# A change to a kernel

A Trainium2 kernel in raw Bass. Each change is traced through the code before it is run; then its result is given, and at the end why.

## The inputs

From the reference program:

~~~python
D_MODEL = 1024
BATCH = 1
SEQ = 512
DEPTH = 2
GRID_W = 64
CTX_LEN = 256
HEAD_DIM = 64
N_MIXERS = 4
GROUP_HEADS = D_MODEL // (N_MIXERS * HEAD_DIM)
GROUP_WIDTH = GROUP_HEADS * HEAD_DIM
KV_HEADS = GROUP_HEADS // 2
KV_WIDTH = KV_HEADS * HEAD_DIM
Q_BLOCK = 128
WINDOW = 128
ROPE_THETA = 10000.0
GLA_DK = HEAD_DIM // 2
GLA_KW = GROUP_HEADS * GLA_DK
GLA_GATE_RANK = 16
GLA_GATE_TAU = 16.0
GLA_CHUNK = 64
MLSTM_CHUNK = 64
D_FF = 4 * D_MODEL
N_MOD = 6
EPS = 1e-6
NEG = -1e30
IN_SPLITS = (GROUP_WIDTH, KV_WIDTH, KV_WIDTH,
             GROUP_WIDTH, KV_WIDTH, KV_WIDTH,
             GLA_KW, GLA_KW, GROUP_WIDTH, GROUP_WIDTH, 2 * GLA_GATE_RANK,
             GROUP_WIDTH, GROUP_WIDTH, GROUP_WIDTH, GROUP_WIDTH,
             2 * GROUP_HEADS, 2 * GROUP_HEADS)
IN_WIDTH = sum(IN_SPLITS)
kernel_name = 'hybrid_parallel_heads_dit_block'
_drawn_inputs = setup_inputs
def setup_inputs(seed: int = 0) -> dict:
    key = jax.random.key(seed)
    ks = jax.random.split(key, 24)
    f32 = jnp.float32
    nrm = lambda k, shape, s: jax.random.normal(k, shape, f32) * s
    D = D_MODEL
    return {
        'x': nrm(ks[0], (BATCH, SEQ, D), 1.0),
        'c': nrm(ks[1], (BATCH, D), 1.0),
        'ctx': nrm(ks[2], (BATCH, CTX_LEN, D), 1.0),
        'c_ctx': nrm(ks[3], (D,), 1.0),
        'w_mod': nrm(ks[4], (DEPTH, D, N_MOD * D), 0.5 * D ** -0.5),
        'b_mod': nrm(ks[5], (DEPTH, N_MOD * D), 0.02),
        'g_norm1': 1.0 + nrm(ks[6], (DEPTH, D), 0.02),
        'g_norm2': 1.0 + nrm(ks[7], (DEPTH, D), 0.02),
        'w_in': nrm(ks[8], (DEPTH, D, IN_WIDTH), D ** -0.5),
        'g_q_a': 1.0 + nrm(ks[9], (DEPTH, HEAD_DIM), 0.02),
        'g_k_a': 1.0 + nrm(ks[10], (DEPTH, HEAD_DIM), 0.02),
        'g_q_b': 1.0 + nrm(ks[11], (DEPTH, HEAD_DIM), 0.02),
        'g_k_b': 1.0 + nrm(ks[12], (DEPTH, HEAD_DIM), 0.02),
        'sink_b': nrm(ks[13], (DEPTH, GROUP_HEADS), 0.5),
        'w_gla_gate': nrm(ks[14], (DEPTH, 2, GLA_GATE_RANK, GLA_KW), GLA_GATE_RANK ** -0.5),
        'b_gla_gate': nrm(ks[15], (DEPTH, 2, GLA_KW), 0.1),
        'g_gla_out': 1.0 + nrm(ks[16], (DEPTH, HEAD_DIM), 0.02),
        'b_mlstm_i': nrm(ks[17], (DEPTH, 2, GROUP_HEADS), 0.1),
        'b_mlstm_f': 3.0 + nrm(ks[18], (DEPTH, 2, GROUP_HEADS), 0.5),
        'g_mlstm_out': 1.0 + nrm(ks[19], (DEPTH, HEAD_DIM), 0.02),
        'w_out': nrm(ks[20], (DEPTH, D, D), D ** -0.5),
        'w_mlp1': nrm(ks[21], (DEPTH, D, D_FF), D ** -0.5),
        'w_mlp2': nrm(ks[22], (DEPTH, D_FF, D), D_FF ** -0.5),
    }
def setup_inputs(seed=0):
    import zlib
    import numpy as np
    out = dict(_drawn_inputs(seed))
    spreads = {}
    factors = {'g_norm1': 6.718,
     'g_norm2': 4.381,
     'g_q_a': 8.0,
     'g_k_a': 8.0,
     'g_q_b': 8.0,
     'g_k_b': 8.0,
     'sink_b': 8.0,
     'b_gla_gate': 8.0,
     'g_gla_out': 8.0,
     'b_mlstm_i': 64.0,
     'g_mlstm_out': 64.0}
    for name, (base, spread) in spreads.items():
        noise = np.random.default_rng([zlib.crc32(name.encode()), seed]).standard_normal(out[name].shape)
        drawn = base * np.exp(spread * noise) if base else spread * noise
        out[name] = __import__('jax').numpy.asarray(drawn.astype(out[name].dtype))
    for name, factor in factors.items():
        out[name] = (out[name] * factor).astype(out[name].dtype)
    return out
~~~

## The kernel

This version passes the check below. Parts that the changes do not touch are left out, as marked.

~~~python
import numpy as np
import concourse.bass as bass
from concourse import mybir
F32 = mybir.dt.float32
F32R = mybir.dt.float32r
BF16 = mybir.dt.bfloat16
U8 = mybir.dt.uint8
ALU = mybir.AluOpType
ACT = mybir.ActivationFunctionType
AX_X = mybir.AxisListType.X
P = 128
D_MODEL = 1024
# ... lines 13 to 28 left out
WC = 256
# ... lines 30 to 36 left out
PHASES = 14
# ... lines 38 to 49 left out
A_PHASES = 7
B_SLOTS = 4
Q1_STEPS = 2 * A_PHASES + 2 * B_SLOTS
# ... lines 53 to 92 left out
class Tally:
# ... lines 94 to 99 left out
    def at(self, back):
        v = self.n + back
        return v if self.term is None else self.term + v
    def enter(self, i, per):
        self.start, self.per = self.n, per
        if i is not None:
# ... lines 106 to 110 left out
def build(nc, x_in, ctx_in, w_big, w_mod, vecs, consts, gla_gate, rows, out):
# ... lines 112 to 384 left out
    X1 = 8 + 2 * A_PHASES * QUARTERS + 2 * OUT_SLOTS
# ... lines 386 to 401 left out
    def w_part1(t, P_, c_):
        return chunk(t, c_) if P_ < A_PHASES else t[:, 4 * c_:4 * c_ + 4, :]
# ... lines 404 to 406 left out
    def raw_of1(P_):
        if P_ == 3:
            return s2_buf
        return mlp_raw1[B_TILES[P_ - A_PHASES] if P_ >= A_PHASES else {0: "11", 1: "12", 2: "21", 4: "11", 5: "12", 6: "22"}[P_]]
# ... lines 411 to 434 left out
    with blk:
        @blk.sync
        def _(sp):
# ... lines 438 to 445 left out
            def load_mod(idx, to=raw[1]):
                if mods.term is not None or mods.n > 0:
# ... lines 448 to 492 left out
            for l in range(DEPTH):
                sp.dma_start(rowc[:], rows[l:l + 1, :].to_broadcast([P, rows.shape[1]])).then_inc(sem("lay_landed"), 16)
                sp.dma_start(wg[:], gla_gate[l]).then_inc(sem("lay_landed"), 16)
                w0, d0 = l * PROJ, l * LAYER_SLOTS
                for s in range(IN_SLOTS):
                    for m in range(2):
                        if in_mod(l, s + 1, m) is not None:
# ... lines 500 to 520 left out
                if l == DEPTH - 1:
# ... lines 522 to 542 left out
                    for q in range(QUARTERS):
# ... lines 544 to 567 left out
                        if more:
                            op_load1(2, q + 1, q, 5)
                            op_load1(0, q + 1, q, 6)
                            for s, name in enumerate(B_TILES):
                                sp.wait_ge(sem("mw_lo"), lo1(q, A_PHASES + s, 1))
                                block1(name, q + 1)
                    continue
# ... lines 575 to 591 left out
                def mlp_loads(i, off, first, last):
                    def mod(j):
                        if i is None:
# ... lines 595 to 598 left out
                    def block(name, ahead, part):
                        load_block(name, off + ahead if i is None else (i, off + ahead), part)
# ... lines 601 to 605 left out
                    def op_load(P_, ahead=0):
                        sp.wait_ge(sem("big_done"), bigs.at(2 * op_user_before(P_) + 2 + 2 * PHASES * ahead))
# ... lines 608 to 610 left out
                    def row_pair(r, ahead=0):
                        n = MODS_1 + Q_ROWS // 2 * (off + ahead - 1) + r
                        if r > 0:
                            sp.wait_ge(sem("row_done"), rows_n.at(2 * r))
                        if i is None:
# ... lines 616 to 691 left out
        def _(gp):
# ... lines 693 to 758 left out
            def mlstm(l):
# ... lines 760 to 766 left out
                def add_outputs(s):
                    for d in range(2):
                        if not joins(l, s):
                            continue
# ... lines 771 to 792 left out
        def _(act):
# ... lines 794 to 798 left out
            def split_hi(w, i=None):
# ... lines 800 to 802 left out
                if i is not None:
# ... lines 804 to 889 left out
            def norm(l, which, n_t, x_total, split=None):
# ... lines 891 to 897 left out
                if split is not None:
# ... lines 899 to 1038 left out
            def mod_copy(i):
                act.wait_ge(sem("mod_summed"), i + 1)
                act.wait_ge(sem("mod_used"), FIRST_MODS + i)
                nc.scalar.activation(mod_part[:], bank(7, 256, WC), ACT.Copy).then_inc(sem("mod_copied"), 1)
# ... lines 1043 to 1049 left out
            def in_proj(l):
                scale = {6: GLA_DK ** -0.5, 10: HD ** -0.5, 11: HD ** -0.5}
                pending = None
                for s in range(IN_SLOTS):
                    for m in range(2):
                        q = 4 * s + 2 * m
                        if pending is not None and (s, m) in GROUPS:
                            mod_out(pending)
                            pending = None
                        if s > 0 and in_mod(l, s, m) is not None:
                            pending = MOD_AT.index((s, m))
                            mod_copy(pending)
# ... lines 1062 to 1186 left out
            def high_w1(q, P_, c_):
                if P_ >= A_PHASES + B_SLOTS:
                    q, P_ = q + 1, P_ - A_PHASES - B_SLOTS
                if q >= QUARTERS:
                    return
                r = (q + P_) % 2
                if P_ in (2, 3, 4, 5):
                    act.wait_ge(sem("mw_sum"), SUM1 + 8 * q + {2: (3, 4), 3: (5, 6), 4: (1, 2), 5: (7, 8)}[P_][c_])
                else:
                    name = B_TILES[P_ - A_PHASES] if P_ >= A_PHASES else {0: "11", 1: "12", 6: "22"}[P_]
                    act.wait_ge(tile_landed(name), TILE1 + 32 * q + (32 if P_ >= A_PHASES else 16))
                if P_ >= 2:
                    act.wait_ge(sem("big_done"), big1(q, P_ - 2, c_ if P_ < A_PHASES else 1))
                elif q > 0:
                    act.wait_ge(sem("big_done"), big1(q - 1, A_PHASES + B_SLOTS - 2 + P_, 1))
                else:
                    act.wait_ge(sem("big_done"), slot_done(2 * PROJ - 2 + P_))
                nc.scalar.activation(w_part1(w_hi[r], P_, c_), w_part1(raw_of1(P_), P_, c_), ACT.Copy).then_inc(sem("mw_hi"), 1)
            def high_a1(P_):
                if P_ >= 3:
                    act.wait_ge(sem("big_done"), big1(0, P_ - 3, 1))
                    act.wait_ge(slot_landed(P_ % 3), op_landed1(0, P_ - 3))
                if P_ in (2, 3, 4, 6):
                    act.wait_ge(sem("t_sum"), TSUM1 + {2: 1, 3: 2, 4: 3, 6: 4}[P_])
                    src = t2b1 if P_ in (2, 3) else op_t1[P_ % 3]
                else:
                    act.wait_ge(sem("h_mlp"), T_("hm").n)
                    src = part_of(h_mlp1, 1, int(P_ == 5), SEQ)
                nc.scalar.activation(op_hi1[P_ % 3][:], src[:, :, :], ACT.Copy).then_inc(sem("op_hi"), 1)
            def mlp_quarter1(q):
                def past_sums1(P_, c_):
                    if not 0 <= P_ < A_PHASES:
                        return
                    at = hid_part1(hid1, P_, c_)
                    if P_ in (0, 2, 3):
                        act.wait_ge(sem("big_done"), big1(q, P_, c_))
                        nc.scalar.activation(at, banks_of(P_, c_, HALF1), ACT.Copy).then_inc(sem("kept"), 1)
                        return
                    if P_ == 6:
                        act.wait_ge(sem("big_done"), big1(q, P_, c_))
                    else:
                        act.wait_ge(sem("hid_ev"), EV1 + 6 * q + 2 * PAST_SUMS.index(P_) + c_ + 1)
                    step(nc.scalar.activation(at, banks_of(P_, c_, HALF1) if P_ == 6 else at, ACT.Relu))
                    nc.scalar.activation(hid_part1(hid_hi1, P_, c_), at, ACT.Square)
                    nc.scalar.activation(at, at, ACT.Square).then_inc(sem("hid_sq"), 1)
# ... lines 1232 to 1240 stand in the diff
                    if P_ >= 5:
                        past_sums1(P_, 0)
                    if not (q == 0 and P_ == 0):
                        high_w1(q, P_ + 2, 0)
                    if P_ < 5 and not (q == 0 and P_ == 0):
                        past_sums1(P_, 0)
            landed_n, sums, tsum, hev, xd = Tally(), Tally(), Tally(), Tally(), Tally()
            landed_n.n = 16
            def high_w(P_, c_):
                p, r, part = P_ % 7, P_ % 2, P_ // 7
                if p in (0, 1, 6):
                    name = {0: "11", 1: "12", 6: "22"}[p]
                    act.wait_ge(tile_landed(name), landed_n.at(16 * (part + 1)))
                    src = chunk(mlp_raw[name], c_)
                else:
                    act.wait_ge(sem("mw_sum"), sums.at(8 * part + {2: (3, 4), 3: (5, 7), 4: (1, 2), 5: (6, 8)}[p][c_]))
                    src = chunk(w_sum[r], c_) if p == 3 else chunk(mlp_raw[{2: "21", 4: "11", 5: "12"}[p]], c_)
                act.wait_ge(sem("big_done"), big.at(2 * (P_ - 2) + c_ + 1))
                nc.scalar.activation(chunk(w_hi[r], c_), src, ACT.Copy).then_inc(sem("mw_hi"), 1)
            def high_a(P_, n_t, first):
                h = n_t // 2
                p, part = P_ % 7, P_ // 7
                u = op_user_before(P_)
                act.wait_ge(sem("big_done"), big.at(2 * u + 2))
                if first and 0 <= u < 7:
                    act.wait_ge(slot_landed(buf(u)), 16 + 32 * (u // 3 + 1))
                t0 = 4 if first and part else 0
                src_t = h_mlp if part != 1 else hid
                if p in (2, 4, 6):
                    act.wait_ge(sem("t_sum"), tsum.at(t0 + {2: 1, 4: 3, 6: 4}[p]))
                    src = t2b[:, :, 0:h] if P_ == 2 else op_t[buf(P_)][:, :, 0:h]
                elif p == 3:
                    act.wait_ge(sem("t_sum"), tsum.at(t0 + 2))
                    src = t2b[:, :, 0:h]
                else:
                    if part == 1:
                        act.wait_ge(sem("hid_sq"), T_("hsq").at({0: 2, 1: 8, 5: 4}[p]))
                    elif P_ == 1:
                        act.wait_ge(sem("h_mlp"), T_("hm").n)
                    src = part_of(src_t, int(p > 0), int(p == 5), n_t)
                nc.scalar.activation(op_hi[buf(P_)][:, :, 0:h], src, ACT.Copy).then_inc(sem("op_hi"), 1)
            def mlp_quarter(l, n_t, first, last, norm_next=False):
                h = n_t // 2
                def past_sums(P_, c_):
                    nh, th = {0: (0, 0), 1: (0, 0), 2: (1, 1), 3: (0, 1), 4: (1, 1), 5: (0, 1), 6: (1, 0)}.get(P_, (0, 0))
                    at = hid[:, 4 * nh + 2 * c_:4 * nh + 2 * c_ + 2, th * h:(th + 1) * h]
                    if P_ in (0, 2, 3):
                        act.wait_ge(sem("big_done"), big.at(2 * P_ + c_ + 1))
                        nc.scalar.activation(at, banks_of(P_, c_, h), ACT.Copy).then_inc(sem("kept"), 1)
                    elif P_ in (1, 4, 5, 6):
                        if P_ == 6:
                            act.wait_ge(sem("big_done"), big.at(2 * P_ + c_ + 1))
                        else:
                            act.wait_ge(sem("hid_ev"), hev.at(2 * PAST_SUMS.index(P_) + c_ + 1))
                        step(nc.scalar.activation(at, banks_of(P_, c_, h) if P_ == 6 else at, ACT.Relu))
                        nc.scalar.activation(at, at, ACT.Square).then_inc(sem("hid_sq"), 1)
                sq = [0, 0]
                def square_x(P_, c_):
                    nh, th = LAST_OF_X[P_]
                    act.wait_ge(sem("x_done"), xd.at(2 * (P_ - 7) + c_ + 1))
                    added = sum(max(0, q - 1) for q in sq)
                    to = sqt[c_] if sq[th] else sqa[th]
                    if sq[th]:
                        act.wait_ge(sem("t_sum"), tsum.at(3))
                    if sq[th] and added:
                        act.wait_ge(sem("acc_added"), T_("acc").n + max(1, added - 1))
                    nc.scalar.activation(to, xT[:, 4 * nh + 2 * c_:4 * nh + 2 * c_ + 2, th * h:(th + 1) * h],
# ... lines 1308 to 1327 stand in the diff
                    split_hi(PROJ)
                    square_x(13, 0)
                    square_x(13, 1)
                    rstd(slice(HALF, T), bank(5, 0, HALF))
                    T_("acc").add(5)
            x_total = 0
            for l in range(DEPTH):
                n_t = T if l == 0 else SEQ
                w0 = l * PROJ
                if l == 0:
                    T_("acc").add(TILES)
                    split_hi(0)
                norm(l, 1, T, x_total)
                in_proj(l)
                attention(l)
                mlstm(l)
                finish(l)
                x_total += KD
                big.add(2 * OUT_SLOTS)
                for s in range(OUT_SLOTS):
                    square(2 * s, n_t, x_total)
                    if s < 2:
                        split_hi(w0 + IN_SLOTS + s + 2)
# ... lines 1351 to 1355 left out
                    if s == 2 and l == 1:
                        for c_ in range(2):
                            high_w1(0, 0, c_)
                if l == DEPTH - 1:
                    norm_mlp(l, n_t, lambda P_, c_: high_w1(0, P_, c_), lambda: high_a1(2), lambda c_: keep_sum(
# ... lines 1361 to 1371 left out
                    continue
                norm_mlp(l, n_t, high_w, lambda: high_a(2, n_t, True), lambda c_: keep_sum(
# ... lines 1374 to 1377 left out
                def counted():
                    for t, per in looped:
                        if t is not own:
# ... lines 1381 to 1395 left out
        def _(dve):
# ... lines 1397 to 1431 left out
            def mod_out(s, i=None, src=bank(6, 0, 4)):
                dve.wait_ge(sem("mod_used"), mod_n.at(FIRST_MODS + 1))
                mod_n.add()
                if i is None and s < MODS_L1:
                    a, b = modall[:, 4 * s:4 * s + 4], lvec(0, LV_BMOD + 2 * s, 2)
                elif i is None:
# ... lines 1438 to 1443 left out
            def mod_copy(src=bank(7, 256, WC), ahead=1):
                dve.wait_ge(sem("mod_summed"), sum_n.at(ahead))
                dve.wait_ge(sem("mod_used"), sum_n.at(FIRST_MODS))
                v.tensor_copy(mod_part[:], src).then_inc(sem("mod_copied"), 1)
                sum_n.add()
            m_first = 2 * (MODS_1 - MOD_SLOTS)
            def row_sum(w, c_, m, i=None):
                at = 2 * (MOD_SLOTS * 2 + m)
                to = modall[:, at:at + 1] if i is None else modall[:, bass.ds(i * (2 * Q_ROWS) + at, 1)]
# ... lines 1453 to 1483 left out
            def norm(l, which, n_t):
# ... lines 1485 to 1519 left out
                for k in range(KD):
                    ahead = first and k > 0 and k % 2 == 0
                    if ahead:
# ... lines 1523 to 1530 left out
                    if k >= 1 and not ahead:
# ... lines 1532 to 1538 left out
            def in_proj(l):
                pending = None
                for s in range(IN_SLOTS):
                    for m in range(2):
                        q = 4 * s + 2 * m
                        if pending is not None and (s, m) in GROUPS:
                            mod_out(pending)
                            pending = None
                        if in_mod(l, s, m) is not None and s == 0:
                            pending = in_mod(l, s, m)
                            mod_copy(bank(7, 256 * (1 - m), WC), 2 - m)
                        elif in_mod(l, s, m) is not None:
# ... lines 1551 to 1577 left out
            def gla_step(l, q):
# ... lines 1579 to 1593 left out
                elif q == 13:
# ... lines 1595 to 1597 left out
                    for d in range(2):
                        v.tensor_copy(dex[:, d, :], ends[d])
                        last = v.tensor_tensor(ex[:, d, :].rearrange("p (j t) -> p j t", t=P), bc(ends[d], P),
# ... lines 1601 to 1665 left out
            def states(l, s):
# ... lines 1667 to 1669 left out
                for d in range(2):
                    a, b = ORDER[d][s], ORDER[d][s + 1]
                    last = v.scalar_tensor_tensor(snap[:, d, b, :], snap[:, d, a, :], dex[:, d, a:a + 1],
# ... lines 1673 to 1712 left out
            def mlstm_gates(l, part):
# ... lines 1714 to 1737 left out
                elif part in (2, 3):
                    if part == 2:
                        step(v.tensor_tensor(r1[R, :], gates[R, :], gates[F, :], ALU.subtract))
                    for s in range(TILES // 2 * (part - 2), TILES // 2 * (part - 1)):
# ... lines 1742 to 1749 left out
                        if s < TILES - 1:
                            for d in range(2):
# ... lines 1752 to 1755 left out
                                last = v.tensor_tensor(mp[r, jn:jn + 1], gates[f, e:e + 1], gates[r, e:e + 1], ALU.add)
# ... lines 1757 to 1858 left out
            def mlstm(l):
# ... lines 1860 to 1865 left out
                def state(s):
                    cur_, nxt = s % 2, (s + 1) % 2
                    for d in range(2):
# ... lines 1869 to 1872 left out
                        else:
                            dve.wait_ge(sem("state_ready"), step_n(l, s - 1, d))
                            for p_ in range(2):
                                last = v.scalar_tensor_tensor(
# ... lines 1877 to 1971 left out
            def norm_mlp(l, n_t, first_sums, low_second):
# ... lines 1973 to 1984 left out
                for k in range(KD):
                    scaled(0, k)
                    if k == 6 and l == 0:
                        mod_out(out_mod(0, 6))
                        mod_copy()
# ... lines 1990 to 2007 left out
            def low_w1(q, P_, c_):
                if P_ >= A_PHASES + B_SLOTS:
                    q, P_ = q + 1, P_ - A_PHASES - B_SLOTS
                if q >= QUARTERS:
                    return
                r = (q + P_) % 2
                dve.wait_ge(sem("mw_hi"), lo1(q, P_, c_))
                v.tensor_tensor(w_part1(w_lo[r], P_, c_), w_part1(raw_of1(P_), P_, c_), w_part1(w_hi[r], P_, c_).bitcast(F32),
                                ALU.subtract).then_inc(sem("mw_lo"), 1)
            def low_a1(P_):
                dve.wait_ge(sem("op_hi"), OP1 + 4 + P_)
                src = {2: t2b1, 3: t2b1, 4: op_t1[1], 6: op_t1[0]}.get(P_)
                src = part_of(h_mlp1, 1, int(P_ == 5), SEQ) if src is None else src[:]
                v.tensor_tensor(op_lo1[P_ % 3][:], src, op_hi1[P_ % 3][:].bitcast(F32),
                                ALU.subtract).then_inc(sem("op_lo"), 1)
            def t_sum1(n):
                to = t2b1[:]
                if n > 2:
                    P_ = {3: 4, 4: 6}[n]
                    to = op_t1[P_ % 3][:]
                    if P_ >= 3:
                        dve.wait_ge(sem("big_done"), big1(0, P_ - 3, 1))
                        dve.wait_ge(slot_landed(P_ % 3), op_landed1(0, P_ - 3))
                if n == 1:
                    dve.wait_ge(sem("h_mlp"), T_("hm").n - 4)
                    a, b = part_of(h_mlp1, 0, 1, SEQ), part_of(h_mlp1, 0, 0, SEQ)
                elif n == 2:
                    dve.wait_ge(sem("h_mlp"), T_("hm").n)
                    dve.wait_ge(sem("op_lo"), OP1 + 4 + 2)
                    a, b = part_of(h_mlp1, 1, 1, SEQ), t2b1[:]
                elif n == 3:
                    a, b = part_of(h_mlp1, 1, 1, SEQ), part_of(h_mlp1, 0, 1, SEQ)
                else:
                    dve.wait_ge(sem("t_sum"), TSUM1 + 3)
                    a, b = part_of(h_mlp1, 1, 0, SEQ), t2b1[:]
                v.tensor_tensor(to, a, b, ALU.subtract).then_inc(sem("t_sum"), 1)
# ... lines 2044 to 2048 left out
            def s2_1(q, c_):
                if q > 0:
                    dve.wait_ge(sem("big_done"), big1(q, 0, 0))
                dve.wait_ge(sem("mw_sum"), SUM1 + 8 * q + 2)
                v.tensor_tensor(chunk(s2_buf, c_), chunk(raw22, c_), chunk(mlp_raw1["11"], c_),
                                ALU.subtract).then_inc(sem("mw_sum"), 1)
            def s4_1(q, c_):
                dve.wait_ge(sem("mw_sum"), SUM1 + 8 * q + 5 + c_)
                dve.wait_ge(sem("mw_lo"), lo1(q, 1, c_))
                at = chunk(mlp_raw1["12"], c_)
                v.tensor_tensor(at, at, chunk(s2_buf, c_), ALU.subtract).then_inc(sem("mw_sum"), 1)
# ... lines 2060 to 2062 left out
                dve.wait_ge(tile_landed("21"), TILE1 + 32 * q + 16)
                dve.wait_ge(sem("mw_lo"), lo1(q, 0, c_))
                at = chunk(mlp_raw1["11"], c_)
                v.tensor_tensor(at, at, chunk(raw21, c_), ALU.subtract).then_inc(sem("mw_sum"), 1)
            def mlp_quarter1(q):
                mt = modt[1][:].rearrange("p (m c) -> p m c", c=2)
                def evict1(P_, c_):
                    if P_ not in PAST_SUMS:
                        return
                    dve.wait_ge(sem("big_done"), big1(q, P_, c_))
                    dve.wait_ge(sem("kept"), EV1 + 6 * q + {1: 0, 4: 2, 5: 4}[P_] + c_ + 1)
                    dst = hid_part1(hid1, P_, c_)
                    v.tensor_tensor(dst, banks_of(P_, c_, HALF1), dst, ALU.add).then_inc(sem("hid_ev"), 1)
                def hid_low1(P_, c_):
                    dve.wait_ge(sem("hid_sq"), SQ1 + 8 * q + {1: 0, 4: 2, 5: 4, 6: 6}[P_] + c_ + 1)
                    v.tensor_tensor(hid_part1(hid_lo1, P_, c_), hid_part1(hid1, P_, c_),
                                    hid_part1(hid_hi1, P_, c_).bitcast(F32), ALU.subtract).then_inc(sem("hid_ready"), 1)
                def residual1(g):
                    dve.wait_ge(sem("big_done"), big1(q, A_PHASES + g // 2, g % 2))
                    v.scalar_tensor_tensor(xT[:, g, 0:SEQ], bank(4 + g % 4), mt[:, 40 + g, 0:1], xT[:, g, 0:SEQ],
                                           ALU.mult, ALU.add).then_inc(sem("x_done"), 1)
                for P_ in range(A_PHASES):
# ... lines 2085 to 2110 stand in the diff
                        hid_low1(5, 0)
                        hid_low1(5, 1)
                    if not (q == 0 and P_ == 1):
                        evict1(P_, 0)
# ... lines 2115 to 2121 stand in the diff
                hid_low1(6, 1)
                dve.wait_ge(sem("x_done"), X1 + KD * q)
                for s in range(B_SLOTS):
                    low_w1(q, A_PHASES + s + 1, 0)
                    low_w1(q, A_PHASES + s + 1, 1)
                    if s == B_SLOTS - 1:
                        s3_1(q + 1, 0)
                        s3_1(q + 1, 1)
                    residual1(2 * s)
                    residual1(2 * s + 1)
            def s3(n, c_):
                dve.wait_ge(tile_landed("21"), land.at(16 * (n + 1)))
                dve.wait_ge(sem("mw_lo"), los.at(PHASES * n + c_ + 1))
                at = chunk(raw[0], c_)
                v.tensor_tensor(at, at, chunk(raw21, c_), ALU.subtract).then_inc(sem("mw_sum"), 1)
            def t_sum(l, n_t, part, n, first):
                h = n_t // 2
                src = hid if part else h_mlp
                t0 = 4 if first and part else 0
                if n == 1 and not part:
                    to = t2b[:, :, 0:h]
                elif n != 2:
                    P_ = 7 * part + {1: 2, 3: 4, 4: 6}[n]
# ... lines 2145 to 2159 left out
                elif n == 2:
                    dve.wait_ge(sem("t_sum"), tsum.at(t0 + 1))
# ... lines 2162 to 2164 left out
                else:
                    if part:
                        dve.wait_ge(sem("hid_sq"), hsq.at(8))
                    dve.wait_ge(sem("t_sum"), tsum.at(t0 + 3))
                    a, b = part_of(src, 1, 0, n_t), t2b[:, :, 0:h]
                v.tensor_tensor(to, a, b, ALU.subtract).then_inc(sem("t_sum"), 1)
            def low_w(P_, c_):
                p, r = P_ % 7, P_ % 2
                dve.wait_ge(sem("mw_hi"), his.at(2 * P_ + c_ + 1))
                src = chunk(w_sum[r], c_) if p == 3 else chunk(
                    mlp_raw[{0: "11", 1: "12", 2: "21", 4: "11", 5: "12", 6: "22"}[p]], c_)
                v.tensor_tensor(chunk(w_lo[r], c_), src, chunk(w_hi[r], c_).bitcast(F32),
                                ALU.subtract).then_inc(sem("mw_lo"), 1)
            def low_a(l, n_t, P_, first):
                h = n_t // 2
                p, r = P_ % 7, buf(P_)
                dve.wait_ge(sem("op_hi"), ophi.at(4 + P_ if first else P_ - 6))
                lo = op_lo[r][:, :, 0:h]
                if p in (2, 4, 6) and P_ != 2:
                    src = op_t[r][:, :, 0:h]
                elif p == 3 or P_ == 2:
                    src = t2b[:, :, 0:h]
                else:
                    src = part_of(hid if P_ // 7 == 1 else h_mlp, int(p > 0), int(p == 5), n_t)
                v.tensor_tensor(lo, src, op_hi[r][:, :, 0:h].bitcast(F32),
                                ALU.subtract).then_inc(sem("op_lo"), 1)
# ... lines 2191 to 2195 left out
            def mlp_quarter(l, n_t, i, first, last, norm_next=False):
                h = n_t // 2
                mt = modt[l][:].rearrange("p (m c) -> p m c", c=2)
                def evict(P_, c_):
                    if P_ < 7 and P_ not in PAST_SUMS:
                        return
                    dve.wait_ge(sem("big_done"), big.at(2 * P_ + c_ + 1))
                    if P_ < 7:
                        nh, th, n = {1: (0, 0, 0), 4: (1, 1, 2), 5: (0, 1, 4)}[P_]
                        dst = hid[:, 4 * nh + 2 * c_:4 * nh + 2 * c_ + 2, th * h:(th + 1) * h]
                        dve.wait_ge(sem("kept"), kept.at(n + c_ + 1))
                        v.tensor_tensor(dst, banks_of(P_, c_, h), dst, ALU.add).then_inc(sem("hid_ev"), 1)
                    else:
                        nh, th = {7: (0, 0), 8: (0, 0), 9: (1, 1), 10: (0, 1), 11: (1, 1), 12: (0, 1), 13: (1, 0)}[P_]
                        dve.wait_ge(sem("x_done"), xd.at(2 * (P_ - 7) + c_ - 1))
                        for g in (2 * c_, 2 * c_ + 1):
                            k = 4 * nh + g
                            b = g + (4 if P_ % 7 in Y_PHASES else 0)
                            for c_i, t0, t1_ in x_spans(l, th):
                                ins = v.scalar_tensor_tensor(xT[:, k, t0:t1_], bank(b, t0 - th * h, t1_ - t0),
                                                             mt[:, 40 + k, c_i:c_i + 1], xT[:, k, t0:t1_],
                                                             ALU.mult, ALU.add)
                        ins.then_inc(sem("x_done"), 1)
                def s2_s4(part, c_):
                    dve.wait_ge(sem("big_done"), big.at(PHASES * part + 2 + c_ + 1))
                    dve.wait_ge(sem("mw_sum"), sums.at(8 * part + 2))
                    s2 = chunk(w_sum[1 - part], c_)
                    v.tensor_tensor(s2, chunk(raw22, c_), chunk(raw[0], c_), ALU.subtract).then_inc(sem("mw_sum"), 1)
                    dve.wait_ge(sem("mw_sum"), sums.at(8 * part + (5, 7)[c_]))
                    dve.wait_ge(sem("mw_lo"), los.at(PHASES * part + 2 + c_ + 1))
                    at = chunk(raw[1], c_)
                    v.tensor_tensor(at, at, s2, ALU.subtract).then_inc(sem("mw_sum"), 1)
# ... lines 2228 to 2233 left out
                    added[0] += 1
                def mod_result(j):
                    if isinstance(i, int):
                        mod_out(MLP_MODS + j + Q_MODS * i)
                    else:
                        mod_out(MLP_MODS + j + Q_MODS, i)
                def row_pair(r):
                    dve.wait_ge(sem("row_landed"), rowl.at(16 * (r + 1)))
                    for x in range(2):
                        m = m_first + 2 * r + x
                        if last:
                            row_sum(row_m[:, x, :], row_cm[:], m + Q_ROWS * (QUARTERS - 2))
                        else:
                            row_sum(row_m[:, x, :], row_cm[:], m, i)
                rows = bank(7, 0, WC)
                for P_ in range(PHASES):
                    part, p = P_ // 7, P_ % 7
                    after = P_ + 1 if P_ + 1 < PHASES or not last else None
                    if first and P_ < 2:
                        after = None
                    if P_ >= 1 and not (first and P_ == 2):
                        evict(P_ - 1, 1)
                    if P_ == 8:
# ... lines 2257 to 2282 stand in the diff
                    if norm_next and P_ == 11:
                        add_sq(2, 0, 1)
                    if norm_next and P_ == 13:
# ... lines 2286 to 2292 stand in the diff
                    if P_ == 13:
# ... lines 2294 to 2300 stand in the diff
                if norm_next:
                    add_sq(7, 0, 0)
                    T_("sq").add(8)
                    T_("acc").add(5)
            for l in range(DEPTH):
                n_t = T if l == 0 else SEQ
                if l == 0:
                    for j in range(TILES):
                        tile_sum(j)
                    T_("sq").add(TILES)
                    T_("acc").add(TILES)
                norm(l, 1, T)
                in_proj(l)
                attention(l)
                mlstm(l)
                finish(l)
                dve.wait_ge(sem("x_back"), 16 * (l + 1))
                for k in range(2 * OUT_SLOTS):
                    if 2 <= k < OUT_MODS[l] + 2:
                        mod_copy()
                    if k == 0:
                        dve.wait_ge(sem("mod_out"), mod_n.at(1))
                    residual(l, n_t, k, 16)
                    add_square(k, n_t)
                    if 2 <= k < OUT_MODS[l] + 2:
                        mod_out(out_mod(l, k - 2))
                    if k == 6 and l == 0:
                        for c_ in range(2):
                            low_w(0, c_)
                            s3(0, c_)
                    elif k == 5 and l == 1:
                        for c_ in range(2):
                            low_w1(0, 0, c_)
                            s3_1(0, c_)
                if l == 0:
                    mod_copy()
                if l == DEPTH - 1:
                    def low_second1():
                        low_a1(1)
                        low_w1(0, 1, 0)
                        low_w1(0, 1, 1)
                    ophi.n = OP1
# ... lines 2343 to 2348 stand in the diff
                    sum_first(0, big1(0, 1, 0), EV1, hid_part1(hid1, 1, 0), HALF1)
                    low_a1(2)
                    low_w1(0, 2, 1)
                    sum_first(1, big1(0, 1, 1), EV1, hid_part1(hid1, 1, 1), HALF1)
                    t_sum1(2)
                    for q in range(QUARTERS):
                        mlp_quarter1(q)
                    continue
                def low_second():
                    low_a(l, n_t, 1, True)
                    low_w(1, 0)
                    low_w(1, 1)
                def first_sums():
                    s1(0, 0)
                    s1(0, 1)
                norm_mlp(l, n_t, first_sums, low_second)
                t_sum(l, n_t, 0, 1, True)
                low_w(2, 0)
                sum_first(0, big.at(3), 0, hid[:, 0:2, 0:HALF], HALF)
                low_a(l, n_t, 2, True)
                low_w(2, 1)
                sum_first(1, big.at(4), 0, hid[:, 2:4, 0:HALF], HALF)
                t_sum(l, n_t, 0, 2, True)
# ... lines 2372 to 2399 left out
        def _(pe):
# ... lines 2401 to 2434 left out
            def mod_rows_sum(at=7 * 512 + 256, src=raw[1]):
                first = mods.term is None and mods.n == 0
# ... lines 2437 to 2450 left out
            def feature_pair(g, r, mov, n_ts, ready, with_mods=False):
                for k in range(KD):
# ... lines 2453 to 2464 left out
                    for m in range(2):
                        for w in (w_hi[r], w_lo[r]):
                            for a, b in feature_spans(n_ts[m]):
                                mm(pair(g + m, a, b - a), w[:, k, m * P:(m + 1) * P], mov[0][:, k, a:b],
                                   start=(k == 0 and w is w_hi[r]), stop=False)
# ... lines 2470 to 2476 left out
            def feature_group(g, r, m, mov, n_t, ready=None, step=None):
                spans = [(0, SEQ)] + ([(SEQ, T)] if n_t == T else [])
                for k in range(KD):
                    if ready is not None:
# ... lines 2481 to 2487 left out
                    if step is not None and k == KD // 2 - 1:
                        gla_step(step[0], step[1])
                if step is not None:
                    gla_step(step[0], step[1] + 1)
            def norm_sum(n_t, acc=tmp[2], n=KD - 2, last=None):
# ... lines 2493 to 2495 left out
                for to, at in parts:
                    ins = mm(to, all_ones, acc[:, at], start=True, stop=last is None)
                if last is not None:
# ... lines 2499 to 2617 left out
            def in_proj(l):
                h0 = T_("h").n
                pending = False
                for s in range(IN_SLOTS):
                    r = wts.n % 2
                    for m in range(2):
                        if (s, m) not in GROUPS:
                            continue
                        g = group_of(s, m)
                        has_mod = in_mod(l, s, m) is not None
# ... lines 2628 to 2836 left out
            def out_proj(l, n_t):
# ... lines 2838 to 2842 left out
                for s in range(OUT_SLOTS):
                    r = wts.n % 2
                    pe.wait_ge(sem("lo_ready"), wts.add())
                    if s == 0:
# ... lines 2847 to 2868 left out
                        continue
# ... lines 2870 to 2887 left out
            def mlp_quarter1(q):
# ... lines 2889 to 2926 left out
                def part_group(s, m, kh):
                    r = (q + A_PHASES + s) % 2
                    g = 2 * s + m
                    pe.wait_ge(sem("mw_lo"), lo1(q, A_PHASES + s, kh))
# ... lines 2931 to 2940 left out
                for P_ in range(A_PHASES):
# ... lines 2942 to 3026 left out
            for l in range(DEPTH):
# ... lines 3028 to 3047 left out
                if l == DEPTH - 1:
                    for q in range(QUARTERS):
                        mlp_quarter1(q)
                    continue
# ... lines 3052 to 3074 left out
def _mod_slots(w):
    n = 2 * D_MODEL
    rows = w[:, n:].T.reshape(-1, 2, P, D_MODEL).transpose(0, 2, 1, 3)
    return np.concatenate([_slots(w[:, :n]), rows.reshape(-1, P, 2 * D_MODEL)])
# ... lines 3079 to 3140 left out
def kernel(**inputs):
# ... lines 3142 to 3169 left out
    arrays = {
        "x_in": a["x"][0], "ctx_in": a["ctx"][0], "w_big": np.concatenate(slots), "w_modl": np.concatenate(mods),
        "vecs": np.concatenate(vrows), "consts": _constants(), "gla_gate": np.stack(gate), "rows": np.stack(row_list),
# ... lines 3173 to 3179 left out
~~~

## The check

Each version is built for the chip and then run in the instruction-level simulator with its race detector on. The run must end, and the outputs must be finite and agree with the reference within bounds. A version can fail by a data race, a semaphore race, a deadlock, NaN or inf, wrong values, a read of memory that it has not written, or a refusal by the build. The simulator fills memory that was never written with NaN and refuses most reads of bytes that still belong to an earlier tile.

## Change 1, to the kernel above

~~~diff
--- before.py
+++ after.py
@@ -1232,9 +1232,22 @@
                 for P_ in range(A_PHASES + B_SLOTS):
                     if P_ == A_PHASES:
                         past_sums1(P_ - 1, 1)
+                    if q == 0 and P_ == 1:
+                        high_w1(0, 3, 0)
+                        high_a1(3)
+                        past_sums1(1, 0)
+                        continue
+                    if q == 0 and P_ == 3:
+                        high_w1(0, 4, 1)
+                        past_sums1(2, 1)
+                        past_sums1(3, 0)
+                        high_a1(5)
+                        past_sums1(3, 1)
+                        high_w1(0, 5, 0)
+                        continue
                     if not (q == 0 and P_ < 2):
                         high_w1(q, P_ + 1, 1)
-                    if P_ < A_PHASES and not (q == 0 and P_ == 1):
+                    if P_ < A_PHASES and not (q == 0 and P_ in (1, 4)):
                         past_sums1(P_ - 1, 1)
                     if 0 < P_ < 5 and q == 0:
                         high_a1(P_ + 2)
@@ -1308,20 +1321,25 @@
                                          ACT.Square).then_inc(sem("sq_ready"), 1)
                     sq[th] += 1
                 for P_ in range(PHASES):
+                    if P_ == 9:
+                        high_a(10, n_t, first)
                     if not (first and P_ < 2) and (P_ + 1 < PHASES or not last):
                         high_w(P_ + 1, 1)
-                    if not (first and P_ == 1):
+                    if not (first and P_ in (1, 2)):
                         past_sums(P_ - 1, 1)
                     done = 8 if P_ == 10 else P_ - 1
                     if norm_next and P_ != 9 and done in LAST_OF_X:
                         square_x(done, 0)
                         square_x(done, 1)
-                    if 6 <= P_ < 13:
+                    if 6 <= P_ < 13 and P_ != 9:
                         high_a(P_ + 1, n_t, first)
-                    if 0 < P_ < 5 and first:
+                    if 0 < P_ < 5 and P_ != 2 and first:
                         high_a(P_ + 2, n_t, first)
                     if not (first and P_ == 0) and (P_ + 2 < PHASES or not last):
                         high_w(P_ + 2, 0)
+                    if first and P_ == 2:
+                        high_a(4, n_t, first)
+                        past_sums(1, 1)
                     if not (first and P_ == 0):
                         past_sums(P_, 0)
                 if norm_next:
@@ -2085,26 +2103,35 @@
                     ahead = not (q == 0 and P_ < 2)
                     if not (q == 0 and P_ == 2):
                         evict1(P_ - 1, 1)
-                    if P_ == 2 and q == 0:
+                    if P_ == 1 and q == 0:
+                        low_w1(0, 3, 0)
                         low_a1(3)
+                    elif P_ == 2 and q == 0:
+                        low_w1(0, 3, 1)
+                        t_sum1(3)
+                        s4_1(0, 0)
+                        low_a1(4)
+                    elif P_ == 3 and q == 0:
+                        low_w1(0, 4, 0)
+                        s4_1(0, 1)
+                        low_w1(0, 4, 1)
+                        low_a1(5)
                     elif P_ == 4 and q == 0:
                         t_sum1(4)
-                    if ahead:
+                        low_w1(0, 5, 0)
+                        low_w1(0, 5, 1)
+                        low_a1(6)
+                    elif ahead:
                         low_w1(q, P_ + 1, 0)
-                    if 2 < P_ < 5 and q == 0:
-                        low_a1(P_ + 2)
-                    if ahead:
                         low_w1(q, P_ + 1, 1)
-                    if P_ == 2:
-                        if q == 0:
-                            t_sum1(3)
+                    if P_ == 2 and q > 0:
                         s4_1(q, 0)
                         s4_1(q, 1)
-                        if q == 0:
-                            low_a1(4)
-                    if P_ == 3:
+                    if P_ == (3 if q else 5):
                         hid_low1(1, 0)
                         hid_low1(1, 1)
+                    elif P_ == 6:
+                        hid_low1(4, 0)
                     elif P_ == 6:
                         hid_low1(4, 0)
                         hid_low1(4, 1)
@@ -2115,7 +2142,7 @@
                     if P_ == 0 and q > 0:
                         s1_1(q, 0)
                         s1_1(q, 1)
-                    elif P_ == 1:
+                    elif P_ == 1 and q > 0:
                         s2_1(q, 0)
                         s2_1(q, 1)
                 hid_low1(6, 0)
@@ -2257,26 +2284,51 @@
                         mod_result(0)
                     if p == 1 and not (first and P_ == 1):
                         s1(part, 1)
-                    elif p == 2:
-                        s2_s4(part, 1)
-                        if first or part:
-                            t_sum(l, n_t, part, 3, first)
                     elif p == 4 and (first or part):
                         t_sum(l, n_t, part, 4, first)
                     if P_ == 7:
                         t_sum(l, n_t, 1, 1, first)
-                    if after is not None:
-                        low_w(after, 0)
-                    if 6 <= P_ < 13:
-                        low_a(l, n_t, P_ + 1, first)
-                    if p == 0 and part:
-                        t_sum(l, n_t, part, 2, first)
-                    if 0 < P_ < 5 and first:
-                        low_a(l, n_t, P_ + 2, first)
-                    if P_ == 7:
-                        mod_copy(rows)
-                    if after is not None:
-                        low_w(after, 1)
+                    if P_ == 1 and first:
+                        s2_s4(0, 0)
+                        low_a(l, n_t, 3, first)
+                        low_w(3, 0)
+                    elif P_ == 2 and first:
+                        s2_s4(0, 1)
+                        low_w(3, 1)
+                        t_sum(l, n_t, 0, 3, first)
+                        low_w(4, 0)
+                        low_a(l, n_t, 4, first)
+                        low_w(4, 1)
+                    elif P_ == 2:
+                        low_w(3, 0)
+                        s2_s4(0, 1)
+                        low_w(3, 1)
+                    elif P_ == 3 and first:
+                        low_a(l, n_t, 5, first)
+                    elif P_ == 9:
+                        low_w(10, 0)
+                        low_a(l, n_t, 10, first)
+                        s2_s4(1, 1)
+                        low_w(10, 1)
+                        t_sum(l, n_t, 1, 3, first)
+                    elif P_ == 8:
+                        low_w(9, 0)
+                        evict(8, 0)
+                        low_a(l, n_t, 9, first)
+                        low_w(9, 1)
+                    else:
+                        if after is not None:
+                            low_w(after, 0)
+                        if 6 <= P_ < 13:
+                            low_a(l, n_t, P_ + 1, first)
+                        if p == 0 and part:
+                            t_sum(l, n_t, part, 2, first)
+                        if P_ == 4 and first:
+                            low_a(l, n_t, 6, first)
+                        if P_ == 7:
+                            mod_copy(rows)
+                        if after is not None:
+                            low_w(after, 1)
                     if P_ == 6 or P_ == 13 and not last:
                         s3(part + 1, 0)
                         s3(part + 1, 1)
@@ -2286,7 +2338,7 @@
                         add_sq(4, 1, 1)
                         add_sq(5, 1, 0)
                         add_sq(6, 1, 1)
-                    if not (first and P_ == 1):
+                    if P_ != 8 and not (first and P_ == 1):
                         evict(P_, 0)
                     if not first and P_ in ROW_SLOTS:
                         row_pair(ROW_SLOTS.index(P_))
@@ -2294,7 +2346,7 @@
                         mod_copy(rows)
                     if p == 0 and not (first and P_ == 0):
                         s1(part, 0)
-                    elif p == 1:
+                    elif p == 1 and not (first and P_ == 1):
                         s2_s4(part, 0)
                 evict(13, 1)
                 mod_result(1)
@@ -2343,6 +2395,8 @@
                     def first_sums1():
                         s1_1(0, 0)
                         s1_1(0, 1)
+                        s2_1(0, 0)
+                        s2_1(0, 1)
                     norm_mlp(l, n_t, first_sums1, low_second1)
                     t_sum1(1)
                     low_w1(0, 2, 0)
~~~

### Trace

1. Hunks in order.
 - ACT `mlp_quarter1`: own orders for q = 0 at `P_` 1 and 3. Touches `w_hi`, `op_hi1`, `hid1`; semaphores `mw_hi`, `op_hi`, `kept`, `hid_sq`.
 - ACT `mlp_quarter`: `high_a(10)` moves ahead of `high_w(10, 1)`; when `first`, `high_a(4)` and `past_sums(1, 1)` move later in `P_` 2.
 - DVE `mlp_quarter1`: new order of `low_w1`, `low_a1`, `t_sum1`, `s4_1` for q = 0; `hid_low1(1, *)` moves to `P_` 5 for q = 0; a new `elif P_ == 6` stands before the old one. Touches `w_lo`, `op_lo1`, `mw_sum`, `hid_lo1`, `hid_ready`.
 - DVE `mlp_quarter1` tail: `s2_1` only for q > 0.
 - DVE `mlp_quarter`: `P_` 1, 2, 3, 8, 9 get their own orders of `s2_s4`, `low_w`, `low_a`, `t_sum`, `evict(8, 0)`; two guards follow them.
 - DVE layer-1 prologue: `s2_1(0, 0)` and `s2_1(0, 1)` join `first_sums1`.

2. ACT and DVE in layer 0, `first`, `P_` 1 and 2. Can the two queues wait on each other? DVE at `P_` 1 issues `s2_s4(0, 0)`. Its s4 half waits `mw_sum` for count 5, which its own s2 half gives, and `mw_lo` for 0 + 2 + 0 + 1 = 3, which `low_w(1, 0)` gives in the prologue. Then `low_a(3)` waits `op_hi` at 4 + 3, and `low_w(3, 0)` waits `mw_hi` at 7. ACT at `P_` 1 issues `high_a(3)` and then `high_w(3, 0)`, the latter waiting `mw_sum` 5. No cycle there. At `P_` 2 DVE issues `s2_s4(0, 1)` (counts 7 and 8), `low_w(3, 1)`, `t_sum` 3, `low_w(4, 0)`, `low_a(4)`, `low_w(4, 1)`. ACT issues `high_w(3, 1)` on count 7, `high_w(4, 0)`, then `high_a(4)` on `t_sum` 3, then `past_sums(1, 1)` on `hid_ev` 2 from the prologue's `sum_first`. `high_w(4, 1)` comes at ACT's `P_` 3 after `past_sums(2, 0)`, whose `big_done` 5 is PE phase 2, fed by earlier operands. Each pair is in the same order on both queues.

3. Layer 0, `P_` 3 and 4, `first`. DVE at 3 runs only `low_a(5)`, and weight 4 is already split. ACT at 3 runs `high_w(4, 1)`, `past_sums(2, 1)`, `high_a(5)`, `high_w(5, 0)` on count 6. At 4 DVE takes the `else` branch: `low_w(5, 0)`, `low_a(6)`, `low_w(5, 1)`; `t_sum` 4 comes first and feeds ACT's `high_a(6)`. This matches.

4. Layer 0, `P_` 8 and 9. `evict(8, 0)` waits `big_done` 17, PE phase 8, whose operands 8 were issued at `P_` 7. `low_a(9)` afterwards waits `high_a(9)`, issued by ACT at `P_` 8. At 9, DVE's `low_w(10, 0)` waits `high_w(10, 0)`, which needs count 8 + 5 from `s2_s4(1, 0)` at the end of DVE's `P_` 8. `low_a(10)` needs `high_a(10)`, p = 3, on `t_sum` t0 + 2 from `P_` 7. `s2_s4(1, 1)` then gives the counts `high_w(10, 1)` needs, before `low_w(10, 1)`. `evict(8, 0)` is not repeated, because the later guard has `P_ != 8`. No loop found.

5. Layer 1, q = 0, weight sums. Does moving `s2_1` break the `mw_sum` numbering? The first `s3_1` pair gives 1 and 2, `s1_1` gives 3 and 4, and `s2_1` still gives 5 and 6, now in `first_sums1`. `s4_1` waits `SUM1 + 5 + c_` and gives 7 and 8. `high_w1` asks (3, 4), (5, 6), (1, 2), (7, 8), so the numbers stand. `s2_1` waits only `SUM1 + 2` for q = 0, as it did. The allocation of `s2_buf` is left out.

6. Layer 1, q = 0, `P_` 1 to 4. ACT: `high_w1(3, 0)`, `high_a1(3)`, `past_sums1(1, 0)`; then `high_w1(3, 1)`, `past_sums1(1, 1)`, `high_a1(4)`, `high_w1(4, 0)`, `past_sums1(2, 0)`; then `high_w1(4, 1)`, the 2 and 3 halves around `high_a1(5)`, and `high_w1(5, 0)` on `SUM1 + 7`. DVE: `low_w1(3, 0)`, `low_a1(3)`; `low_w1(3, 1)`, `t_sum1(3)`, `s4_1(0, 0)`, `low_a1(4)`; `low_w1(4, 0)`, `s4_1(0, 1)`, `low_w1(4, 1)`, `low_a1(5)`. `past_sums1(3, 0)` waits PE phase 3, whose weight and operand low parts DVE issues before its `low_a1(5)`. `past_sums1(3, 1)` is not repeated at `P_` 4, because the guard is `P_ in (1, 4)`. At 4 DVE issues `t_sum1(4)`, then `low_w1(5, *)`, then `low_a1(6)`, matching ACT's `high_a1(6)`. Orders agree.

7. `hid_low1` in DVE `mlp_quarter1`. The new chain is `if P_ == (3 if q else 5):` with `hid_low1(1, 0)` and `hid_low1(1, 1)`; then `elif P_ == 6:` with `hid_low1(4, 0)` only; then the old `elif P_ == 6:` holding `(4, 0)`, `(4, 1)`, `(5, 0)`, `(5, 1)`. Can the second arm ever run? For `P_` = 6 the first `elif` is taken, and for other `P_` both are false. The arm is dead for every q.

8. Count for q = 0. Before: parts 1, 4, 5, 6, two halves each, 8 increments of `hid_ready` in the quarter, matching `SQ1 + 8 * q` on `hid_sq`. After: `(1, 0)`, `(1, 1)`, `(4, 0)`, `(6, 0)`, `(6, 1)`, which is 5. In a middle and the last quarter it is again 5, so the shortfall grows by 3 each time. Nothing else printed writes `hid_lo1` or increments `hid_ready`. `(4, 1)`, `(5, 0)` and `(5, 1)` of `hid_lo1` are written in no quarter.

9. What does the missing count stop? The consumer is PE's down projection, `part_group`, which must take `hid_lo1`; its `hid_ready` lines are left out. It has to order reads of eight halves after eight DVE writes, so in q = 0 some threshold reaches past 5. DVE after `hid_low1(6, 1)` goes to `low_w1` and `residual1(0)`, which waits `big_done` `big1(0, 7, 0)`, a PE group of that projection. PE would wait for `hid_ready`, DVE for PE, and no later `hid_low1` can be reached.

10. Alternative ends. If a PE group needed only 4 or 5 counts, it could read `(4, 1)` or a part-5 half that was never written, before the hang. The full hidden width is needed in each output group, so a wait beyond 5 is met in the very first groups.

11. Weighing. The reordered prologues keep consistent counts on the printed lines. The shadowed `elif` removes three of eight `hid_ready` increments in every quarter, on every schedule. The forecast is a stall in layer 1, q = 0, with PE short on `hid_ready` and DVE held at `residual1`; a read of unwritten `hid_lo1` is the less likely first sign.

Verdict before the run: it deadlocks (chance of passing: 3 in 100).

### Result

The version deadlocked.

~~~text
DeadlockException: Deadlock detected!
simulate(): machine quiescent with 42 timeline(s) still parked — deadlock:
  core 0 I-15403: parked on SemWait { wait: SyncWait { sync_type: semaphore, id: 255, ant_name: Some("hid_ready"), wait_mode: sem_ge_imm, wait_value: Some(6), wait_reg: None }, receive_overhead_ns: 29 }
  core 0 I-17444: parked on SemWait { wait: SyncWait { sync_type: semaphore, id: 96, ant_name: Some("barrier_Pool_Activation_PE_DVE_SP_gather"), wait_mode: sem_ge_imm, wait_value: Some(4), wait_reg: None }, receive_overhead_ns: 8 }
  core 0 I-3321: parked on SemWait { wait: SyncWait { sync_type: semaphore, id: 128, ant_name: Some("big_done"), wait_mode: sem_ge_imm, wait_value: Some(190), wait_reg: None }, receive_overhead_ns: 8 }
  core 0 I-6836: parked on SemWait { wait: Sy
~~~

## Trying a fix

Steps 7 to 9 found this fault: the shadowed `elif P_ == 6:` leaves five `hid_ready` increments in quarter 0, and the message parks one wait at 6. The line for `big_done` 190 names no engine. The message is cut after I-6836.

~~~diff
--- before.py
+++ after.py
@@ -2133,6 +2133,4 @@
                     elif P_ == 6:
                         hid_low1(4, 0)
-                    elif P_ == 6:
-                        hid_low1(4, 0)
                         hid_low1(4, 1)
                         hid_low1(5, 0)
~~~

With one arm left, `P_` 6 again issues all four halves of parts 4 and 5, so each quarter gives eight `hid_ready` increments in the order that `SQ1 + 8 * q` expects. The new orders of change 1 stay. The failing run stopped inside layer 1, so the reordered layer 0 and the earlier `s2_1` were already simulated. The remaining risk lies in the later quarters, whose printed order is the old one, and in the final values. Chance of passing: 91 in 100.

The patched version passed the check.

The pass confirms that eight `hid_ready` increments in a quarter let layer 1 finish with correct values; the patched version was not run on a chip. The patch cures the fault and gives up only the added arm; the reordering stays, and no hunk of it was tested alone. That DVE stops at `residual1(0)` was a guess at left-out lines, which the pass does not settle. The printed code shows no other place to mend.

## Why change 1 failed

The rule that decides the case comes from the code: only the first true arm of an if chain runs. Before the change the arms tested `P_ == 3` and `P_ == 6`, so neither could hide the other.

On a chip (not run) the wait would be just as unsatisfiable, and the Trainium skill's page on debugging hangs names unsatisfiable semaphore waits as a cause of kernel hangs.

The trace in hindsight. The forecast of a deadlock was right. Steps 7 and 8 decided it, and both hold.

Step 9 rested on left-out PE wait lines when it said that a threshold "reaches past 5"; the message settles that a wait beyond the supply exists. Its naming of `residual1(0)` as the DVE stop is not settled: the `big_done` 190 line names no engine, and the count that `big1` gives is left out. Step 10's doubt, a read of an unwritten half first, is settled as to what the check reported: the deadlock. The layer-0 and prologue orders in steps 2 to 6 stand unchanged in the patched version, which supports closing them.

To carry over. When a change reorders calls inside an if/elif chain, look for two arms with the same condition, and recount the increments of each semaphore that the arms' calls give per trip against the count before the change.
